# A change to a kernel

A Trainium2 kernel in Tile. Each change is traced through the code before it is run; then its result is given, and at the end why.

## The inputs

From the reference program:

~~~python
D_MODEL = 2048
BATCH = 1
SEQ = 256
DEPTH = 1
D_MIX = D_MODEL
D_SSM = D_MIX // 2
D_ATTN = D_MIX - D_SSM
HEAD_DIM = 64
N_HEADS = D_ATTN // HEAD_DIM
SSM_GROUP = 16
N_SSM_GROUPS = D_SSM // SSM_GROUP
SSM_STATE = 64
DILATIONS = ((128, 1), (512, 4), (2048, 16))
D_FF = ((8 * D_MODEL // 3 + 127) // 128) * 128
DT_MIN = 0.001
DT_MAX = 0.1
EPS = 1e-6
NEG_INF = -1e30
_first_inputs = first_inputs
_narrow_inputs = first_inputs
GRID_W = 64
CTX_LEN = 256
NH_A = 8
DK_A = 128
DV_A = 256
QK_A = NH_A * DK_A
V_A = NH_A * DV_A
CONV_W = 3
CHUNK = 64
M_INIT = -1e30
NH_B = 16
NKV_B = 4
HD_B = 128
Q_B = NH_B * HD_B
KV_B = NKV_B * HD_B
ROT_HALF = HD_B // 2
ROPE_THETA = 10000.0
Q_BLOCK = 128
ALPHA = (2 * DEPTH) ** 0.25
BETA = (8 * DEPTH) ** -0.25
KV_WIDTHS = (2 * QK_A, V_A, 4 * NH_A, KV_B, KV_B)
N_KV = 2 * QK_A + V_A + 4 * NH_A + 2 * KV_B
OUT_WIDTHS = (V_A, V_A, Q_B, Q_B, 2 * D_MODEL)
N_IN = N_KV + 2 * V_A + 2 * Q_B + 2 * D_MODEL
_drawn_inputs = setup_inputs
def setup_inputs(seed=0):
    out = dict(first_inputs(seed))
    for name, value in second_inputs(seed + 1).items():
        if name != "x":
            out[name + "_2"] = value
    return out
def setup_inputs(seed=0):
    import zlib
    import numpy as np
    out = dict(_drawn_inputs(seed))
    spreads = {}
    factors = {}
    for name, (base, spread) in spreads.items():
        noise = np.random.default_rng([zlib.crc32(name.encode()), seed]).standard_normal(out[name].shape)
        drawn = base * np.exp(spread * noise) if base else spread * noise
        out[name] = __import__('jax').numpy.asarray(drawn.astype(out[name].dtype))
    for name, factor in factors.items():
        out[name] = (out[name] * factor).astype(out[name].dtype)
    return out
~~~

## The kernel

This version passes the check below. Parts that the changes do not touch are left out, as marked.

~~~python
import math
from itertools import chain
import numpy as np
from concourse import mybir
import concourse.bass as bass
import concourse.tile as tile
F32 = mybir.dt.float32
F32R = mybir.dt.float32r
I32 = mybir.dt.int32
AF = mybir.ActivationFunctionType
OP = mybir.AluOpType
AX = mybir.AxisListType
PSUM = bass.MemoryType.PSUM
DRAM = bass.MemoryType.DRAM
P = 128
# ... lines 16 to 32 left out
class Stream:
    RAW = 3
    HI = 4
    LO = 3
    def __init__(self, K, plan):
        self.K, self.plan = K, plan
        self.off, at = {}, {}
# ... lines 40 to 45 left out
        for p, (name, k0, nk, n0, w) in enumerate(plan or []):
            for u in range(0, nk, 2):
                self.units.append((p, u, min(2, nk - u), w))
# ... lines 49 to 51 left out
    def ask(self, key):
        if self.plan is None:
            self.asked.append(key)
        else:
            assert self.plan[len(self.asked)] == key, (key, self.plan[len(self.asked)])
            self.asked.append(key)
    def load(self, upto):
        K = self.K
# ... lines 60 to 68 left out
    def round(self, upto):
        K = self.K
        while self.nh < min(upto, len(self.units)):
# ... lines 72 to 76 left out
            hi = K.wpool.tile([P, 1024], F32R, tag="whi", name="whi", bufs=self.HI + 1)
            K.nc.scalar.activation(hi[:, :nu * w], raw, AF.Copy)
            self.parts[self.nh] = hi, raw, nu * w
            self.nh += 1
    def split(self, upto):
        K = self.K
        while self.ns < min(upto, len(self.units)):
            hi, raw, n = self.parts[self.ns]
            lo = K.wpool.tile([P, 1024], F32R, tag="wlo", name="wlo", bufs=self.LO + 1)
            K.nc.vector.tensor_sub(lo[:, :n], raw, hi[:, :n].bitcast(F32))
            self.parts[self.ns] = hi, lo
            self.ns += 1
    def unit(self):
        if self.plan is None:
# ... lines 91 to 96 left out
class Core:
    def __init__(self, nc, tc, a, plan):
        self.nc, self.tc, self.a = nc, tc, a
        self.dry = plan is None
# ... lines 101 to 106 left out
    def pools(self, ctx):
        tp = lambda **k: ctx.enter_context(self.tc.tile_pool(**k))
# ... lines 109 to 129 left out
    def ps(self, name="tp", shape=(P, 512)):
        return self.tps.tile(list(shape), F32, tag="tp", name=name)
    def defer(self, ticks, fn):
        self.later.append([self.now + ticks, fn])
# ... lines 134 to 168 left out
    def gemm(self, form, name, kts, n0, w, xT, evac, early=False):
# ... lines 170 to 172 left out
        while i < nK:
            ks = kts[i:i + (2 if early and i < 4 else 4)]
            self.stream.ask((name, ks[0], len(ks), n0, w))
            for u0 in range(0, len(ks), 2):
                hi, lo = self.stream.unit()
                for j in range(min(2, len(ks) - u0)):
                    xh, xl = xT[ks[u0 + j]]
                    first, last = i == 0, i == nK - 1
                    wh, wl = hi[:, j * w:(j + 1) * w], lo[:, j * w:(j + 1) * w]
                    if form == "B":
                        for t in range(2):
                            ts = slice(t * 128, t * 128 + 128)
# ... lines 185 to 187 left out
                            nc.tensor.matmul(o, xl[:, ts], wh, start=False, stop=last)
                    else:
                        for n in range(w // 128):
                            ns = slice(n * 128, n * 128 + 128)
                            o = acc[:, n // 2, n % 2 * 256:n % 2 * 256 + 256]
                            sk = dict(skip_group_check=True)
                            nc.tensor.matmul(o, wh[:, ns], xh, start=first and n % 2 == 0, stop=False, **sk)
                            nc.tensor.matmul(o, wh[:, ns], xl, start=False, stop=False, **sk)
                            nc.tensor.matmul(o, wl[:, ns], xh, start=False, stop=last, **sk)
# ... lines 197 to 208 left out
    def to_xT(self, src, kts, xT, gain=None):
        nc = self.nc
        for i in range(0, len(kts), 2):
            pair = kts[i:i + 2]
            p = self.ps("tr")
            for j, kt in enumerate(pair):
# ... lines 215 to 217 left out
            if gain is None and len(pair) == 2:
                hi, lo = xT[pair[0]].two
                p3 = p[:].rearrange("p (a b) -> p a b", a=2)
                nc.scalar.activation(hi, p3, AF.Copy)
                nc.vector.tensor_sub(lo, p3, hi.bitcast(F32))
                continue
            pj = lambda j: p[:, j * 256:j * 256 + 256]
            for j, kt in enumerate(pair):
                nc.scalar.activation(xT[kt][0], pj(j), AF.Copy, scale=gain(kt) if gain else 1.0)
            for j, kt in enumerate(pair):
                hi, lo = xT[kt]
                if gain is None:
                    nc.vector.tensor_sub(lo, pj(j), hi.bitcast(F32))
                else:
                    nc.vector.scalar_tensor_tensor(lo, pj(j), gain(kt), hi.bitcast(F32), op0=OP.mult, op1=OP.subtract)
# ... lines 233 to 246 left out
class Norm:
    def __init__(self, K, name, n):
        self.K, self.name = K, name
        self.ss = K.s(name + "ss", (P, 2, n), bufs=1)
    def add(self, t, i, x):
        j = self.K.m4("junk", (P, 512))
        self.K.nc.scalar.activation(j[:], x, AF.Square, accum_out=self.ss[:, t, i:i + 1])
    def mean(self, width):
        K, v = self.K, self.K.nc.vector
# ... lines 256 to 260 left out
        K, m = self.K, self.mean(width)
        return K.rsqrt(m[:], (P, 2), self.name + "r")
def ffn(K, w, xT, rstd, h, finished, before_last=None):
# ... lines 264 to 269 left out
    def gate_up(b):
        start, width = blocks[b]
        G[b] = K.new_xT(8, "gT")
        for c0, cw in chunks(width):
# ... lines 274 to 276 left out
            def ev_gate(acc):
                for t in range(2):
                    nc.scalar.activation(sg[:, t, :cw], acc[:, t, :cw], AF.Silu, scale=rstd()[:, t:t + 1])
# ... lines 280 to 283 left out
            K.gemm("B", w + "_w_gate", kx, n0, cw, xT, ev_gate, early=w == "ffn1" and n0 == 0)
            K.gemm("B", w + "_w_up", kx, n0, cw, xT, ev_up)
# ... lines 286 to 289 left out
    def down(b):
        k0, nk = blocks[b][0] // 128, blocks[b][1] // 128
        for i, (n0, nw) in enumerate(chunks(D)):
# ... lines 293 to 298 left out
            K.gemm("B", w + "_w_down", [k0 + k for k in range(nk)], n0, nw, {k0 + k: G[b][k] for k in range(nk)}, ev)
# ... lines 300 to 328 left out
def ssm_prep(K):
# ... lines 330 to 341 left out
    K.mag = K.c("mag", sh)
    K.turn = K.c("turn", sh)
# ... lines 344 to 359 left out
    nc.scalar.activation(c[:], ar[:], AF.Sin, bias=K.halfpi[:], scale=-1.0)
    nc.scalar.activation(s[:], r[:], AF.Sin)
    yield 2400, 2
    nr, ni, den, fr, fi, t = (new() for q in ("nr", "ni", "den", "fr", "fi", "st"))
# ... lines 364 to 366 left out
    v.tensor_mul(den[:], lr[:], lr[:])
    v.tensor_mul(t[:], li[:], li[:])
    v.tensor_add(den[:], den[:], t[:])
    v.reciprocal(den[:], den[:])
    for f, p, q, op in ((fr, nr, ni, OP.add), (fi, ni, nr, OP.subtract)):
# ... lines 372 to 374 left out
        v.tensor_mul(f[:], f[:], den[:])
    yield 3500
    o = K.dram.tile([2, P, 32, 32], F32, name="cfold")
    K.cfold = o
# ... lines 379 to 391 left out
    K.steps = K.t1("steps")
    nc.gpsimd.dma_start(K.steps[:], a["steps"])
    K.rot = K.dram.tile([16, P, 1024], F32, name="rot")
    for jq in range(0, 16, 2):
        fs, phs, es = [], [], []
        for jp in (jq, jq + 1):
            z = K.m4("rf", (P, 2, 2, 256))
            f, ph = z[:, 0], z[:, 1]
            for i in range(2):
                r0 = K.turn[:, 2 * jp + i:2 * jp + i + 1]
                nc.scalar.activation(ph[:, i], K.steps[:], AF.Copy, scale=r0)
# ... lines 403 to 405 left out
            fs.append(f)
            phs.append(ph)
            yield 1300
        for i in range(2):
            e = K.m4("rot", (P, 2, 2, 256))
            nc.scalar.activation(e[:, 0], phs[i][:], AF.Sin, bias=K.halfpi[:], scale=-TWO_PI)
            nc.scalar.activation(e[:, 1], fs[i][:], AF.Sin, scale=TWO_PI)
            nc.gpsimd.dma_start(K.rot[jq + i], e[:].rearrange("p a b c -> p (a b c)"))
            yield 1800
def mod_vectors(K):
    nc = K.nc
    K.cs = K.c("cs", (P, 2, 16))
    nc.gpsimd.dma_start(K.cs[:, 0], K.a["c_x"])
    nc.gpsimd.dma_start(K.cs[:, 1], K.a["c_ctx"])
    yield 0, 4
    nc.scalar.activation(K.cs[:], K.cs[:], AF.Silu)
    K.modT = K.c("modT", (P, 2, 2, 16))
    K.gate = K.dram.tile([1, D], F32, name="gate")
def mod_rows(K, rows, thirds):
    nc, v, a = K.nc, K.nc.vector, K.a
    for third in thirds:
        for half in range(2):
            n0 = third * D + half * 1024
# ... lines 429 to 441 left out
            for kt in range(16):
                fetch(kt + 2)
                w = raws.pop(kt)
                for row in rows:
                    v.scalar_tensor_tensor(accs[row][:], w[:], K.cs[:, row, kt:kt + 1], accs[row][:], op0=OP.mult, op1=OP.add)
                    yield 1130.0, 4 - 2 * len(rows)
            yield 0, 3
            for row in rows:
                acc = accs[row]
                if third < 2:
                    out = K.modT[:, row, third, half * 8:half * 8 + 8]
                    for q in range(0, 8, 4):
                        p = K.ps("mp", (P, 4, P))
                        for b in range(4):
                            nc.tensor.transpose(p[:, b], acc[:, (q + b) * 128:(q + b) * 128 + 128], K.ident[:])
                        v.tensor_reduce(out[:, q:q + 4], p[:], axis=AX.X, op=OP.add)
                        yield 600
                    if third:
                        v.tensor_scalar(out, out, 1.0, None, op0=OP.add)
                else:
                    g = K.m4("grow")
                    for q in range(2):
                        p = K.ps("mp")
                        nc.tensor.matmul(p[0:1, :], K.ones[:, 0:1], acc[:, q * 512:q * 512 + 512], start=True, stop=True)
                        nc.scalar.activation(g[0:1, q * 512:q * 512 + 512], p[0:1, :], AF.Copy)
                    nc.gpsimd.dma_start(K.gate[:, half * 1024:half * 1024 + 1024], g[0:1, :])
            yield 300
def layer_stats(K, x, name):
    v = K.nc.vector
    st = K.s(name + "st", (P, 4, 6), bufs=2)
    mv = K.s(name + "mv", (P, 2), bufs=2)
    e = K.s(name + "e", (P, 1), bufs=2)
    for q in range(4):
        v.bn_stats(st[:, q], x[:, q * 512:q * 512 + 512])
    v.bn_aggr(mv[:], st[:].rearrange("p a b -> p (a b)"))
    v.tensor_scalar(e[:], mv[:, 1:2], EPS, None, op0=OP.add)
    return mv, K.rsqrt(e[:], (P, 1), name + "q")
def ctx_norm(K):
    nc, v = K.nc, K.nc.vector
    K.cnorm = K.dram.tile([2, P, D], F32, name="cnorm")
    for t in range(2):
        x = K.b8("ctx")
        nc.gpsimd.dma_start(x[:], K.a["ctx"][t * 128:t * 128 + 128, :])
        yield 0, 3
        mv, r = layer_stats(K, x, "cn")
        yield 3500
        v.tensor_scalar(x[:], x[:], mv[:, 0:1], r[:], op0=OP.subtract, op1=OP.mult)
        nc.gpsimd.dma_start(K.cnorm[t], x[:])
        yield 1200
def token_row(K, r, name):
    nc = K.nc
    p = K.ps("row")
    for t in range(2):
        nc.tensor.transpose(p[:, t * 128:t * 128 + 128], r[:, t:t + 1].to_broadcast([P, P]), K.ident[:])
    row = K.s(name, (P, 256), bufs=1)
    nc.vector.tensor_copy(row[:], p[:, :256])
    return row
class TokenSquares:
    def __init__(self, K, name):
        self.K, self.name = K, name
        self.sum = None
    def add(self, x):
        K = self.K
        sq = K.t1("sq")
        K.nc.scalar.activation(sq[:], x, AF.Square)
        if self.sum is None:
            self.sum = sq
        else:
            K.nc.gpsimd.tensor_add(self.sum[:], self.sum[:], sq[:])
    def done(self, width):
        K, nc = self.K, self.K.nc
        p = K.ps("ssp")
        for t in range(2):
            nc.tensor.matmul(p[:, t:t + 1], self.sum[:, t * 128:t * 128 + 128], K.ones[:, 0:1], start=True, stop=True)
        m = K.s(self.name + "ms", (P, 2), bufs=1)
        nc.vector.tensor_scalar(m[:], p[:, 0:2], 1.0 / width, EPS, op0=OP.mult, op1=OP.add)
        return K.rsqrt(m[:], (P, 2), self.name + "r")
def ssm_states(K, uT):
    nc, v, a = K.nc, K.nc.vector, K.a
    B, C, E = {}, {}, {}
    def fetch(jp):
        if jp >= 16:
            return
        if jp % 2 == 0:
            kt = jp // 2
            B[kt] = K.t1("sB", (P, 2, 128))
            nc.gpsimd.dma_start(B[kt][:], a["s_b"][kt])
            C[kt] = K.t1("sC", (P, 2, 4, 32))
            for i in range(2):
# ... lines 531 to 565 stand in the diff
        for ri in range(2):
# ... lines 567 to 586 stand in the diff
    yT.update(K.new_xT(8, "yT"))
    for k in range(8):
        nc.scalar.activation(uT[:, k], uT[:, k], AF.Gelu_apprx_tanh)
        nc.scalar.activation(yT[k][0], uT[:, k], AF.Copy)
        v.tensor_sub(yT[k][1], uT[:, k], yT[k][0].bitcast(F32))
        if k % 2:
            yield 700
def attend1(K, qT, kT, vt, mix, sq):
# ... lines 595 to 618 stand in the diff
        for e in range(2):
            p = K.ps("apt")
            for i in range(3):
                o = slice(i * 128, i * 128 + 128)
                nc.tensor.transpose(p[:, o], s[:, e, o], K.ident[:])
            nc.scalar.activation(PT[kt][:, e], p[:, :384], AF.Copy)
    def out(kt):
        x = PT.pop(kt)
        p = K.ps("ao")
        for s in range(2):
            for e in range(2):
                h = slice(128 * kt + 64 * e, 128 * kt + 64 * e + 64)
                o = p[64 * e:64 * e + 64]
                if s == 0:
                    nc.tensor.matmul(o[:, :256], vt[:, 0, h], x[:, e, 0:256], start=True, stop=False, skip_group_check=True)
                else:
                    nc.tensor.matmul(o[:, 128:256], vt[:, 1, h], x[:, e, 256:384], start=False, stop=True,
                                     skip_group_check=True)
        hi, lo = mix[kt]
        g = K.gain_attn[:, kt:kt + 1]
        nc.scalar.activation(hi, p[:, :256], AF.Copy, scale=g)
        v.scalar_tensor_tensor(lo, p[:, :256], g, hi.bitcast(F32), op0=OP.mult, op1=OP.subtract)
        sq.add(p[:, :256])
    for kt in range(10):
        if kt < 8:
            S[kt] = K.m4("aS", (P, 2, 384))
            yield from scores(kt, 0)
        if 0 <= kt - 2 < 8:
            out(kt - 2)
            yield 350, 0 if kt < 8 else 2
        if kt < 8:
            yield from scores(kt, 1)
        if 0 <= kt - 1 < 8:
            turn(kt - 1)
            yield 0, 0 if kt < 7 else 2
def conv(K, acc, kts, y, scale):
    nc, v = K.nc, K.nc.vector
    for n, kt in enumerate(kts):
        x = acc[:, n // 2, n % 2 * 256:n % 2 * 256 + 256]
        w = lambda j: K.convw[:, j, kt:kt + 1]
        nc.scalar.activation(y[:, n], x, AF.Identity, scale=w(1), bias=w(3))
        v.scalar_tensor_tensor(y[:, n, 1:256], x[:, 0:255], w(0), y[:, n, 1:256], op0=OP.mult, op1=OP.add)
        v.scalar_tensor_tensor(y[:, n, 0:255], x[:, 1:256], w(2), y[:, n, 0:255], op0=OP.mult, op1=OP.add)
        yield 800
    nc.scalar.activation(y, y, AF.Silu)
    if scale:
        v.tensor_scalar(y, y, scale, None, op0=OP.mult)
    yield 700
DK = 128.0 ** -0.5
def ctx_columns(K, xT):
    nc, v = K.nc, K.nc.vector
    kx = list(range(16))
    K.ck = K.dram.tile([2, P, 1024], F32, name="ck")
    K.cv = K.dram.tile([2, P, 2048], F32, name="cv")
    K.cb = K.dram.tile([2, P, 1056], F32, name="cb")
    tasks = []
    for i in range(2):
        def after(acc, i=i):
            y = K.m4("cky", (P, 4, 256))
            yield from conv(K, acc, [8 + 4 * i + n for n in range(4)], y[:], DK)
            yield 0, 2
            z = K.m4("ckt", (P, 2, 512))
            for t in range(2):
                p = K.ps("ckp")
                for n in range(4):
                    nc.tensor.transpose(p[:, n * 128:n * 128 + 128], y[:, n, t * 128:t * 128 + 128], K.ident[:])
                nc.scalar.activation(z[:, t], p[:], AF.Copy)
                nc.gpsimd.dma_start(K.ck[t, :, i * 512:i * 512 + 512], z[:, t])
                yield 300
        def ev(acc):
            tasks.append(K.spawn(after(acc), first=True))
        K.gemm("T", "w_in_2", kx, 1024 + 512 * i, 512, xT, ev)
    def keep(dst, n0, w):
        def ev(acc):
            z = K.m4("ckeep", (P, 2, 512))
            nc.scalar.activation(z[:, :, :w], acc[:, :, :w], AF.Copy)
            for t in range(2):
                nc.gpsimd.dma_start(dst[t, :, n0:n0 + w], z[:, t, :w])
        return ev
    for n0 in range(0, 2048, 512):
        K.gemm("B", "w_in_2", kx, 2048 + n0, 512, xT, keep(K.cv, n0, 512))
    for n0, w in ((0, 288), (288, 256)):
        K.gemm("B", "w_in_2", kx, 4096 + n0, w, xT, keep(K.cb, n0, w))
    K.finish(*tasks)
def ctx_values(K, xT):
    nc = K.nc
    def ev(acc):
        z = K.m4("ckeep", (P, 2, 512))
        nc.scalar.activation(z[:], acc[:], AF.Copy)
        for t in range(2):
            nc.gpsimd.dma_start(K.cb[t, :, 544:1056], z[:, t])
    K.gemm("B", "w_in_2", list(range(16)), 4096 + 544, 512, xT, ev)
def ctx_again(K, xT):
    nc, v = K.nc, K.nc.vector
    for q in range(4):
# ... lines 714 to 718 left out
        for k in range(4):
            hi, lo = xT[4 * q + k]
            nc.scalar.activation(hi, x[:, k], AF.Copy)
            v.tensor_sub(lo, x[:, k], hi.bitcast(F32))
        yield 1300
def next_norm(K, h, gain, name, xT, R, spill=None):
    N = Norm(K, name, 4)
    def fin(i):
        c = slice(i * 512, i * 512 + 512)
        for t in range(2):
            N.add(t, i, h[t][:, c])
            if spill is not None:
# ... lines 731 to 740 left out
    K.ident = K.c("ident", (P, P))
# ... lines 742 to 744 left out
    K.gain = lambda i: (lambda kt: g[:, i, kt:kt + 1])
def constants1(K):
    nc, a = K.nc, K.a
    yield 0, 6
    for name, shape in (("ones", (P, 1)), ("mask1", (P, 384)), ("halfpi", (P, 1)), ("ssd", (P, 8)), ("glub", (P, 8)),
# ... lines 750 to 753 left out
def block1(K):
# ... lines 755 to 758 left out
    for n in range(4):
        for t in range(2):
            c = slice(n * 512, n * 512 + 512)
# ... lines 762 to 777 left out
    K.share = 1060.0
    early = [K.spawn(chain(constants1(K), mod_vectors(K), ctx_norm(K), ssm_prep(K), mod_rows(K, (0, 1), (0, 1))))]
    K.hspill = K.dram.tile([2, P, D], F32, name="hspill")
# ... lines 781 to 783 left out
    K.share = 1600.0
    r2 = R["n2"]
    K.defer(5, lambda: R.update(rb=token_row(K, r2, "rb")))
    uT, qT, kT = (K.b8(n, (P, 8, 256)) for n in ("uT", "qT", "kT"))
# ... lines 788 to 795 left out
    for dst, n0 in ((uT, 3072), (qT, 0), (kT, 1024)):
        for i in range(2):
            K.gemm("T", "w_in", kx, n0 + 512 * i, 512, xT2, keepT(dst, i))
        if dst is uT:
            ssm = K.spawn(ssm_states(K, uT))
    cT = {}
    K.cuT = K.dram.tile([P, 16, 256], F32, name="cuT")
# ... lines 803 to 807 left out
    def ctx_turn(x, k0):
        p = K.ps("tr")
# ... lines 810 to 812 left out
                nc.tensor.transpose(p[:, o:o + 128], x[:, t, (k0 % 4 + j) * 128:(k0 % 4 + j) * 128 + 128], K.ident[:])
        x2 = affine(K, p, k0, 1, cT)
        nc.gpsimd.dma_start(K.cuT[:, k0:k0 + 2, :], x2[:])
    def ctx_half(q, x):
        cT.update({8 * q + k: z for k, z in K.new_xT(8, "cT").items()})
        for z in range(2):
            for k in range(2):
                k0 = 8 * q + 4 * z + 2 * k
                K.defer(2 * z + k, lambda y=x[z], k0=k0: ctx_turn(y, k0))
    for i in range(2):
        def ev(acc):
            for t in range(2):
                nc.scalar.activation(vt[:, t, i * 512:i * 512 + 512], acc[:, t], AF.Copy, scale=r2[:, t:t + 1])
        if i == 1:
            cu = [ctx_load(z) for z in range(2)]
            K.defer(3, lambda: ctx_half(0, cu))
            K.defer(5, lambda: cu.extend(ctx_load(2 + z) for z in range(2)))
        K.gemm("B", "w_in", kx, 2048 + 512 * i, 512, xT2, ev)
    K.flush()
    ctx_half(1, cu[2:])
    mixA = K.new_xT(8, "mixA")
    sqA = TokenSquares(K, "sqA")
    att = K.spawn(attend1(K, qT, kT, vt, mixA, sqA), first=True)
    ctx_columns(K, cT)
    K.flush()
    K.finish(att)
    rA = sqA.done(1024)
    h = [K.b8(f"h{t}") for t in range(2)]
    for t in range(2):
        nc.sync.dma_start(h[t][:], K.hspill[t])
    def add_to_h(rr, n0):
        def ev(acc):
            for t in range(2):
                o = h[t][:, n0:n0 + 512]
                v.scalar_tensor_tensor(o, acc[:, t], rr[:, t:t + 1], o, op0=OP.mult, op1=OP.add)
        return ev
    shift = {8 + k: x for k, x in mixA.items()}
    def attn_half(chunk):
        K.gemm("B", "w_out", [8 + k for k in range(8)], 512 * chunk, 512, shift, add_to_h(rA, 512 * chunk))
    attn_half(0)
    K.finish(ssm)
    yT = {}
    gl = K.spawn(ssm_gelu(K, uT, yT))
    attn_half(1)
    K.finish(gl)
    mixS = K.new_xT(8, "mixS")
    sqS = TokenSquares(K, "sqS")
    def glu_out(acc, i):
        for n in range(4):
            kt = 4 * i + n
            sg = K.t1("sg1")
            nc.scalar.activation(sg[:], acc[:, n // 2, n % 2 * 256:n % 2 * 256 + 256], AF.Sigmoid,
                                 bias=K.glub[:, kt:kt + 1])
            v.tensor_mul(uT[:, kt], uT[:, kt], sg[:])
            hi, lo = mixS[kt]
            g = K.gain_ssm[:, kt:kt + 1]
            nc.scalar.activation(hi, uT[:, kt], AF.Copy, scale=g)
            v.scalar_tensor_tensor(lo, uT[:, kt], g, hi.bitcast(F32), op0=OP.mult, op1=OP.subtract)
            sqS.add(uT[:, kt])
            yield 800
    tasks = []
    for i in range(2):
        def ev(acc):
            tasks.append(K.spawn(glu_out(acc, i), first=True))
        K.gemm("T", "ssm_w_glu", list(range(8)), 512 * i, 512, yT, ev)
    attn_half(2)
    attn_half(3)
    K.finish(*tasks)
    rS = sqS.done(1024)
    xT3 = {}
    fin = next_norm(K, h, K.gain(2), "n3", xT3, R)
    for i, n0 in enumerate(range(0, D, 512)):
        def ev(acc):
            add_to_h(rS, n0)(acc)
            fin(i)
        K.gemm("B", "w_out", list(range(8)), n0, 512, mixS, ev)
    return h, xT3, R
def affine(K, p, kt, row, dst):
    hi, lo = dst[kt].two
    x = K.t2("aff", (P, 2, 256))
# ... lines 893 to 899 stand in the diff
ALPHA = 2.0 ** 0.25
def log_sigmoid(K, x, sh, out):
    v = K.nc.vector
    y, t, p = (K.s("ls" + q, sh, bufs=1) for q in "ytp")
    v.scalar_tensor_tensor(t[:], x, -1.0, x, op0=OP.mult, op1=OP.min)
    exp_exact(K, t[:], sh, "e", y[:])
    yield 3000
    v.tensor_scalar(t[:], y[:], 2.0, None, op0=OP.add)
    v.reciprocal(t[:], t[:])
    v.tensor_mul(y[:], y[:], t[:])
    v.tensor_mul(t[:], y[:], y[:])
    v.tensor_scalar(p[:], t[:], 1.0 / 15, None, op0=OP.mult)
    for k in (13, 11, 9, 7, 5, 3):
        v.scalar_tensor_tensor(p[:], p[:], 1.0 / k, t[:], op0=OP.add, op1=OP.mult)
    v.scalar_tensor_tensor(p[:], p[:], 1.0, y[:], op0=OP.add, op1=OP.mult)
    v.tensor_scalar(t[:], x, 0.0, None, op0=OP.min)
    v.scalar_tensor_tensor(out, p[:], -2.0, t[:], op0=OP.mult, op1=OP.add)
def gate_rows(K, raw, m0):
    nc, v = K.nc, K.nc.vector
    g = K.s("gg", (P, 2, 32), bufs=1)
    v.tensor_tensor(g[:], raw, K.bif[:, None, :].to_broadcast([P, 2, 32]), op=OP.add)
    g5 = g[:].rearrange("p t (d k h) -> p t d k h", d=2, k=2)
    f, lf = K.s("gf", (P, 2, 2, 8), bufs=1), K.s("glf", (P, 2, 2, 8), bufs=1)
    ig = K.s("gi", (P, 2, 2, 8), bufs=1)
    for t in range(2):
        v.tensor_copy(f[:, t], g5[:, t, :, 1, :])
        v.tensor_copy(ig[:, t], g5[:, t, :, 0, :])
    flat = lambda z: z[:].rearrange("p t d h -> p (t d h)")
    yield from log_sigmoid(K, flat(f), (P, 32), flat(lf))
    yield 3000, 3
    z = K.m4("growi", (8, 4, 256))
    rows = z[:, 0:2], z[:, 2:4]
    for src, dst in ((lf, rows[0]), (ig, rows[1])):
        for d in range(2):
            p = K.ps("gp")
            for t in range(2):
                nc.tensor.transpose(p[0:8, t * 128:t * 128 + 128], src[:, t, d, :], K.ident[:])
            v.tensor_copy(dst[:, d, :], p[0:8, :256])
    yield 1200
    z = K.m4("growb", (8, 4, 256))
    b, a, M = z[:, 0:2], rows[1], z[:, 2:4]
    one = K.ones[0:8, 0:1].to_broadcast([8, 256])
    for d in range(2):
        x = (lambda z: z[:, 0, :]) if d == 0 else (lambda z: z[:, 1, ::-1])
        v.tensor_tensor_scan(x(b), one, x(rows[0]), 0.0, op0=OP.mult, op1=OP.add)
        v.tensor_sub(a[:, d, :], a[:, d, :], b[:, d, :])
        v.tensor_tensor_scan(x(M), one, x(a), -3e38, op0=OP.mult, op1=OP.max)
        if m0 is not None:
            v.tensor_scalar(M[:, d, :], M[:, d, :], m0[:, d:d + 1], None, op0=OP.max)
    K.gr = b, a, M
    yield 3500
def rows_to_cols(K, rows, name):
    nc = K.nc
    out = K.s(name, (P, 2, 2, 8), bufs=1)
    p = K.ps("rc")
    for t in range(2):
        for d in range(2):
            o = (t * 2 + d) * 8
            nc.tensor.transpose(p[:, o:o + 8], rows[:, d, t * 128:t * 128 + 128], K.ident[0:8, 0:8])
    nc.vector.tensor_copy(out[:].rearrange("p t d h -> p (t d h)"), p[:, :32])
    return out
def ctx_post(K):
    nc, v = K.nc, K.nc.vector
    raw = K.s("craw", (P, 2, 32), bufs=1)
    for t in range(2):
        nc.gpsimd.dma_start(raw[:, t], K.cb[t, :, 0:32])
    yield 0, 2
    yield from gate_rows(K, raw[:], None)
    b, a, M = K.gr
    K.m0 = K.c("m0", (8, 2))
    nx = K.s("cnx", (8, 2), bufs=1)
    w = K.t2("cw", (8, 2, 256))
    for d, end in ((0, 255), (1, 0)):
        v.tensor_add(K.m0[:, d:d + 1], b[:, d, end:end + 1], M[:, d, end:end + 1])
        v.tensor_scalar(nx[:, d:d + 1], M[:, d, end:end + 1], -1.0, None, op0=OP.mult)
        nc.scalar.activation(w[:, d], a[:, d], AF.Exp, bias=nx[:, d:d + 1])
    yield 400, 2
    wT = rows_to_cols(K, w, "cwT")
    K.m0c = K.c("m0c", (P, 2, 8))
    p = K.ps("m0p")
# ... lines 980 to 982 left out
    K.C0 = K.dram.tile([8, P, 2, 257], F32, name="C0")
    for h in range(8):
# ... lines 985 to 994 left out
        if h % 4 == 0:
            nc.scalar.activation(kh[:], k[:], AF.Copy)
# ... lines 997 to 999 left out
        for d in range(2):
            yh, yl = (K.t2(n, (P, 2, 258), F32R) for n in ("cph", "cpl"))
            for t in range(2):
                nc.scalar.activation(yh[:, t], x[:, t], AF.Copy, scale=wT[:, t, d, h:h + 1])
# ... lines 1004 to 1008 left out
            p = K.ps("cp")
            hs = slice(h % 4 * 128, h % 4 * 128 + 128)
            for t in range(2):
                for i, (l, r) in enumerate(((kh, yh), (kh, yl), (kl, yh))):
                    nc.tensor.matmul(p[:, :258], l[:, t, hs], r[:, t], start=t + i == 0, stop=t + i == 3)
            o = K.t2("cpo", (P, 257))
            nc.scalar.activation(o[:], p[:, :257], AF.Copy)
# ... lines 1016 to 1020 left out
    K.kbT = K.dram.tile([P, 4, 256], F32, name="kbT")
# ... lines 1022 to 1033 left out
def rope(K, x, cs, out):
    v = K.nc.vector
    tmp = K.m4("rt", (P, 2, 512))
    for t in range(2):
        b4 = lambda z: z[:, t][:, None, :].to_broadcast([P, 4, 128])
        h4 = lambda z: z[:, t].rearrange("p (h e) -> p h e", h=4)
        v.tensor_tensor(h4(out), h4(x), b4(cs[0]), op=OP.mult)
        y = x[:, t].rearrange("p (h b s e) -> p h b s e", h=4, b=2, s=2)
        z = tmp[:, t].rearrange("p (h b s e) -> p h b s e", h=4, b=2, s=2)
        w = cs[1][:, t].rearrange("p (b s e) -> p b s e", b=2, s=2)
# ... lines 1044 to 1047 left out
def key_norm(K, x, cs, outT, n0):
# ... lines 1049 to 1052 left out
    if cs is None:
        v.tensor_tensor(y[:].rearrange("p t (h e) -> p (t h) e", h=4), x[:].rearrange("p t (h e) -> p (t h) e", h=4),
                        K.knw[:, None, :].to_broadcast([P, 8, 128]), op=OP.mult)
    else:
        rope(K, x, cs, y)
# ... lines 1058 to 1060 left out
    for hp in range(2):
        p = K.ps("kt")
# ... lines 1063 to 1067 left out
        nc.scalar.activation(outT[:, 2 * hp:2 * hp + 2, n0:n0 + 256], p[:].rearrange("p (h t) -> p h t", h=2), AF.Copy)
    yield 0
def query_prep(K, c, x, qT):
# ... lines 1071 to 1080 left out
    for hp in range(2):
        p = K.ps("qt")
# ... lines 1083 to 1088 left out
        nc.scalar.activation(qT[:, g:g + 2, :], p[:].rearrange("p (h t) -> p h t", h=2), AF.Copy)
        yield 0
def attend2(K, lane, lanes, qT, kT, va):
    nc, v = K.nc, K.nc.vector
    def parts(x, hi, lo):
        nc.scalar.activation(hi, x, AF.Copy)
        v.tensor_sub(lo, x, hi.bitcast(F32))
    for g in range(lane, 4, lanes):
        O = K.m4("o2", (P, 2, 512))
        kk = K.m4("k2", (P, 2, 512), F32R)
        parts(kT[:, g, :], kk[:, 0], kk[:, 1])
        yield 700
        for hh in range(4):
            h = 4 * g + hh
            Pm = K.m4("P2", (P, 2, 512))
            mx, den = K.s("mx2", (P, 2)), K.s("den2", (P, 2))
            qh, ql = (K.t1(n, (P, 256), F32R) for n in ("q2h", "q2l"))
            parts(qT[h // 8][:, h % 8, :], qh[:], ql[:])
            yield 350, 2
            for t in range(2):
                p = K.ps("s2")
                for i, (l, r) in enumerate(((qh, 0), (qh, 1), (ql, 0))):
                    nc.tensor.matmul(p[:], l[:, t * 128:t * 128 + 128], kk[:, r], start=i == 0, stop=i == 2)
                v.tensor_reduce(mx[:, t:t + 1], p[:], axis=AX.X, op=OP.max)
                v.tensor_mul(mx[:, t:t + 1], mx[:, t:t + 1], K.qs[:, 1, t, h:h + 1])
                nc.scalar.activation(Pm[:, t], p[:], AF.Exp, bias=mx[:, t:t + 1], scale=K.qs[:, 0, t, h:h + 1],
                                     accum_out=den[:, t:t + 1])
                yield 700
            yield 0, 2
            v.reciprocal(den[:], den[:])
            PT = K.m4("PT2", (P, 2, 512))
            for t in range(2):
                p = K.ps("pt2")
                for s in range(4):
                    nc.tensor.transpose(p[:, s * 128:s * 128 + 128], Pm[:, t, s * 128:s * 128 + 128], K.ident[:])
                if t:
                    nc.scalar.activation(PT[:, t], p[:], AF.Copy)
# ... lines 1126 to 1129 left out
            for t in range(2):
                p = K.ps("o2p")
# ... lines 1132 to 1134 left out
                v.tensor_scalar(O[:, t, hh * 128:hh * 128 + 128], p[:, :128], den[:, t:t + 1], None, op0=OP.mult)
# ... lines 1136 to 1138 left out
def mlstm_gates(K, raw):
# ... lines 1140 to 1145 left out
    nc.scalar.activation(w[:], w[:], AF.Exp)
# ... lines 1147 to 1150 left out
    K.pick = K.c("pick", (8, 8), F32R)
# ... lines 1152 to 1154 left out
    K.mg = nM, aT, emT
    yield 100
def mlstm(K, qT, kT):
# ... lines 1158 to 1169 left out
    def scores(h):
        W, qi = K.m4("mW", (P, 2, 384)), K.t2("mqi", (P, 2, 256))
        m = K.ps("mM", (P, 2, 256))
        sel = K.pick[:, h:h + 1].to_broadcast([8, P])
        for i in range(2):
            nc.tensor.matmul(m[:].rearrange("p d t -> p (d t)"), sel, nM[:, i], start=i == 0, stop=i == 1)
        for d in range(2):
            for s, (o, t0, n) in enumerate(PARTS[d]):
                v.tensor_scalar(W[:, d, o:o + n], m[:, d, t0:t0 + n], aT[:, s, d, h:h + 1], 0.0, op0=OP.add, op1=OP.min)
            nc.scalar.activation(W[:, d], W[:, d], AF.Exp)
            for s, (o, t0, n) in enumerate(PARTS[d]):
                od = o + 128 * s - t0
                blk = W[:, d, od:od + 128]
                f = 1 - 2 * d
                nc.gpsimd.affine_select(out=blk, in_=blk, pattern=[[f, 128]], base=0, channel_multiplier=-f,
                                        compare_op=OP.is_ge, fill=0.0)
            nc.scalar.activation(qi[:, d], m[:, d], AF.Exp, bias=K.m0c[:, d, h:h + 1])
            v.tensor_mul(qi[:, d], qi[:, d], qT[:, h, :])
            yield 900, 1
        p = K.ps("mS", (P, 2, 256))
        for s in range(2):
            nc.tensor.matmul(p[:, s], kT[:, h, s * 128:s * 128 + 128], qT[:, h, :], start=s == 0, stop=True,
                             skip_group_check=True)
        for d in range(2):
            for s, (o, t0, n) in enumerate(PARTS[d]):
                v.tensor_tensor(W[:, d, o:o + n], W[:, d, o:o + n], p[:, s, t0:t0 + n], op=OP.mult)
        yield 1050
        hold.append((W, qi))
    def rest(h, W, qi, x):
        H = K.t2("mH", (P, 2, 256))
        for d in range(2):
            for t in range(2):
                p = K.ps("mN")
# ... lines 1203 to 1206 left out
                ls.append((qi[:, d, t * 128:t * 128 + 128], 2 + d))
                for i, (l, r) in enumerate(ls):
# ... lines 1209 to 1220 left out
        for t in range(2):
            j = K.t1("mj")
            nc.scalar.activation(j[:], H[:, t], AF.Square, accum_out=ss[:, t:t + 1])
# ... lines 1224 to 1232 left out
    for h in range(9):
        if h < 8:
            yield from scores(h)
# ... lines 1236 to 1247 left out
    K.qs = K.c("qs", (P, 2, 2, 16))
# ... lines 1249 to 1251 left out
    K.ropeq, K.ropek = (tab[:, 0], tab[:, 1]), (tab[:, 2], tab[:, 3])
# ... lines 1253 to 1268 left out
def block2(K, h, R):
    nc, v, a = K.nc, K.nc.vector, K.a
    kx = list(range(16))
    uT = K.new_xT(16, "uT2")
# ... lines 1273 to 1275 left out
    def normed(q):
        for k0 in (4 * q, 4 * q + 2):
            p = K.ps("tr")
# ... lines 1279 to 1282 left out
            affine(K, p, k0, 0, uT)
    def norm(q):
        for t in range(2):
            c = slice(q * 512, q * 512 + 512)
# ... lines 1287 to 1293 left out
    qT = [K.b8("q2T", (P, 8, 256)) for _ in range(2)]
    kT, va = K.b8("k2T", (P, 4, 512)), K.b8("v2", (P, 4, 512))
    nc.gpsimd.dma_start(kT[:, :, 0:256], K.kbT[:])
# ... lines 1297 to 1301 left out
    def ev_a(acc):
        v.tensor_copy(ifx[:], acc[:, :, 0:32])
        nc.scalar.activation(kraw[:, :, 0:256], acc[:, :, 32:288], AF.Copy)
    def ev_b(acc):
        nc.scalar.activation(kraw[:, :, 256:512], acc[:, :, :256], AF.Copy)
        tasks.append(K.spawn(key_norm(K, kraw, K.ropek, kT, 256)))
    def ev_c(acc):
        nc.scalar.activation(va[:, 2:4], acc[:], AF.Copy)
    for (n0, w), ev in (((0, 288), ev_a), ((288, 256), ev_b), ((544, 512), ev_c)):
        K.gemm("B", "w_in_2", kx, NIF + n0, w, uT, ev)
    for c in range(4):
        def ev(acc):
            x = K.m4("qraw", (P, 2, 512))
            nc.scalar.activation(x[:], acc[:], AF.Copy)
            tasks.append(K.spawn(query_prep(K, c, x, qT[c // 2])))
        K.gemm("B", "w_in_2", kx, NQB + 512 * c, 512, uT, ev)
    K.o2 = K.dram.tile([2, P, D], F32, name="o2")
    K.share = 1500.0
    mk, mq = K.b8("mk", (P, 8, 256)), K.b8("mq", (P, 8, 256))
    def ev_conv(dst, kt0):
        def ev(acc):
            y = dst[:, kt0 % 8:kt0 % 8 + 4, :]
            convs.append(K.spawn(conv(K, acc, [kt0 + n for n in range(4)], y, DK if dst is mk else None), first=True))
# ... lines 1325 to 1327 left out
    for i, (dst, kt0) in enumerate(((mk, 8), (mk, 12), (mq, 0), (mq, 4))):
        K.gemm("T", "w_in_2", kx, 128 * kt0, 512, uT, ev_conv(dst, kt0))
        if i == 0:
            K.finish(*tasks)
            att = [K.spawn(attend2(K, l, 2, qT, kT, va)) for l in range(2)]
            gts = K.spawn(mlstm_gates(K, ifx[:]))
    K.mv = K.dram.tile([2, P, D], F32, name="mv")
    for n0 in range(0, D, 512):
        def ev(acc):
            z = K.m4("ckeep", (P, 2, 512))
            nc.scalar.activation(z[:], acc[:], AF.Copy)
            for t in range(2):
                nc.gpsimd.dma_start(K.mv[t, :, n0:n0 + 512], z[:, t])
        K.gemm("B", "w_in_2", kx, NV + n0, 512, uT, ev)
    K.finish(*convs)
    K.finish(gts)
    K.hn = K.dram.tile([2, P, D], F32, name="hn")
# ... lines 1345 to 1351 left out
    for n0 in range(0, D, 512):
# ... lines 1353 to 1357 left out
        def ev(acc):
            th = K.m4("th", (P, 2, 512))
            for t in range(2):
                nc.scalar.activation(th[:, t], acc[:, t], AF.Tanh, scale=0.5)
# ... lines 1362 to 1364 left out
        K.gemm("B", "w_in_2", kx, NZB + n0, 512, uT, ev)
    K.mb = K.dram.tile([2, P, D], F32, name="mb")
    for n0 in range(0, D, 512):
        th = K.m4("thg", (P, 2, 512))
        def ev_g(acc):
            for t in range(2):
                nc.scalar.activation(th[:, t], acc[:, t], AF.Tanh, scale=0.5)
# ... lines 1372 to 1375 left out
        K.gemm("B", "w_in_2", kx, NGB + n0, 512, uT, ev_g)
        K.gemm("B", "w_branch_b_2", kx, n0, 512, ybT, ev_w)
    tg = [K.b8("tg", (P, 2, 1024)) for _ in range(2)]
    for i, n0 in enumerate(range(0, D, 512)):
        def ev(acc):
            for t in range(2):
                nc.scalar.activation(tg[i // 2][:, t, i % 2 * 512:i % 2 * 512 + 512], acc[:, t], AF.Tanh, scale=0.5)
        K.gemm("B", "w_in_2", kx, NGA + n0, 512, uT, ev)
    K.finish(*ml)
    yaT = {}
    for n0 in range(0, D, 512):
# ... lines 1387 to 1389 left out
        def ev_o(acc):
            th = K.m4("th", (P, 2, 512))
            for t in range(2):
                nc.scalar.activation(th[:, t], acc[:, t], AF.Tanh, scale=0.5)
            v.scalar_tensor_tensor(hn[:], th[:], 1.0, hn[:], op0=OP.add, op1=OP.mult)
        def ev_z(acc):
            th = K.m4("th", (P, 2, 512))
            for t in range(2):
                nc.scalar.activation(th[:, t], acc[:, t], AF.Tanh, scale=0.5)
# ... lines 1399 to 1401 left out
        K.gemm("B", "w_in_2", kx, NOA + n0, 512, uT, ev_o)
        K.gemm("B", "w_in_2", kx, NZA + n0, 512, uT, ev_z)
# ... lines 1404 to 1407 left out
    for i, n0 in enumerate(range(0, D, 512)):
# ... lines 1409 to 1418 left out
        K.gemm("B", "w_branch_a_2", kx, n0, 512, yaT, ev)
# ... lines 1420 to 1438 left out
    for n0, w in chunks(1536) + [(1536, 256), (1792, 256)]:
        def ev(acc):
            c = slice(n0, n0 + w)
# ... lines 1442 to 1449 left out
        K.gemm("B", "w_out_2", kx, n0, w, mT, ev)
# ... lines 1451 to 1460 left out
    p = K.ps("co")
# ... lines 1462 to 1465 left out
    for n0, w in chunks(D):
        c = slice(n0, n0 + w)
        for t in range(2):
            p = K.ps("fo")
# ... lines 1470 to 1472 left out
def last_norm(K, h, R):
    nc, v = K.nc, K.nc.vector
    N = Norm(K, "n4", 4)
    K.x1 = K.dram.tile([2, P, D], F32, name="x1")
# ... lines 1477 to 1480 left out
    def fin(i):
        c = slice(i * 512, i * 512 + 512)
# ... lines 1483 to 1498 left out
def program(K):
    from contextlib import ExitStack
    with ExitStack() as ctx:
# ... lines 1502 to 1504 left out
        K.share = 1100.0
# ... lines 1506 to 1508 left out
        def before_last():
            K.finish(post)
            again.append(K.spawn(ctx_again(K, R["cT"])))
# ... lines 1512 to 1519 left out
def pack(plan,W):
    out={}; seen=set()
    for key in plan:
        if key in seen: continue
        seen.add(key); n,k0,nk,n0,w=key
        out.setdefault(n,[]).append(W[n][k0*128:(k0+nk)*128,n0:n0+w].reshape(nk,128,w).transpose(1,0,2).reshape(-1))
    return {"w_"+n:np.concatenate(v) for n,v in out.items()}
def small(I):
# ... lines 1528 to 1533 left out
    a["mask1"]=np.ascontiguousarray(np.concatenate([m[:128,:128],m[128:]],1))
    a["steps"]=np.broadcast_to(np.arange(256,dtype=f),(128,256)).copy(); a["halfpi"]=np.full((128,1),np.pi/2,f)
    a["gains"]=np.ascontiguousarray(np.stack([cols(I[n][0],16) for n in("ffn1_norm","mix_norm","ffn2_norm")],1))
    a["ssd"]=cols(I["ssm_d"][0],8); a["glub"]=cols(I["ssm_b_glu"][0],8)
# ... lines 1538 to 1542 left out
    for n,k in(("s_cre","ssm_c_re"),("s_cim","ssm_c_im")):
        z=np.zeros((2,64,32,2,16),f)
        C=I[k][0].reshape(32,2,16,64)
        for g in range(2): z[g,:,:,g,:]=C[:,g].transpose(2,0,1)
# ... lines 1547 to 1579 left out
def kernel(**inputs):
    import concourse.bacc as bacc
    from concourse.bass_utils import run_bass_kernel_spmd
    I = {k: np.asarray(v) for k, v in inputs.items()}
# ... lines 1584 to 1597 left out
~~~

## The check

Each version is built for the chip and then run in the instruction-level simulator with its race detector on. The run must end, and the outputs must be finite and agree with the reference within bounds. A version can fail by a data race, a semaphore race, a deadlock, NaN or inf, wrong values, a read of memory that it has not written, or a refusal by the build. The simulator fills memory that was never written with NaN and refuses most reads of bytes that still belong to an earlier tile. Tile gives a tile its slot at its first write; tiles of one tag take their slots in the order in which the code first writes them, while other ready work may be reordered; a deadlock over slots is found when the kernel is built.

## Change 1, to the kernel above

~~~diff
--- before.py
+++ after.py
@@ -531,35 +531,33 @@
                 nc.gpsimd.dma_start(C[kt][:, i], K.cfold[i, :, 4 * kt:4 * kt + 4, :])
         E[jp] = K.m4("rot", (P, 2, 2, 256))
         nc.gpsimd.dma_start(E[jp][:].rearrange("p a b c -> p (a b c)"), K.rot[jp])
-    def out(jp, re, im):
-        kt, half = divmod(jp, 2)
+    def out(kt, ws):
         p = K.ps("sy")
-        for ri, s in enumerate((re, im)):
-            for j in range(2):
-                q = 32 * (2 * half + j)
-                nc.tensor.matmul(p[q:q + 32, :256], C[kt][:, ri, 2 * half + j], s[:, j], start=ri == 0, stop=ri == 1,
+        for ri in range(2):
+            for j in range(4):
+                q = 32 * j
+                nc.tensor.matmul(p[q:q + 32, :256], C[kt][:, ri, j], ws[j // 2][:, ri, j % 2], start=ri == 0, stop=ri == 1,
                                  skip_group_check=True)
-        q = slice(64 * half, 64 * half + 64)
-        v.scalar_tensor_tensor(uT[q, kt, :], uT[q, kt, :], K.ssd[q, kt:kt + 1], p[q, :256], op0=OP.mult, op1=OP.add)
+        v.scalar_tensor_tensor(uT[:, kt, :], uT[:, kt, :], K.ssd[:, kt:kt + 1], p[:, :256], op0=OP.mult, op1=OP.add)
     fetch(0)
     yield 0, 2
-    last = None
+    ws = []
     for jp in range(16):
         kt, half = divmod(jp, 2)
         fetch(jp + 1)
         c, e = E[jp][:, 0], E[jp][:, 1]
         w, t = K.m4("ssw", (P, 2, 2, 256)), K.m4("sst", (P, 2, 2, 256))
+        bs = [K.ps("bu", (P, 2, 256)) for j in range(2)]
+        for ri in range(2):
+            for j in range(2):
+                q = 32 * (2 * half + j)
+                nc.tensor.matmul(bs[j][:, ri], B[kt][q:q + 32, ri], uT[q:q + 32, kt, :], start=ri == 0, stop=True,
+                                 skip_group_check=True)
         for j in range(2):
-            b = K.ps("bu", (P, 2, 256))
-            q = 32 * (2 * half + j)
-            for ri in range(2):
-                nc.tensor.matmul(b[:, ri], B[kt][q:q + 32, ri], uT[q:q + 32, kt, :], start=ri == 0, stop=True,
-                                 skip_group_check=True)
+            b = bs[j]
             v.tensor_tensor(w[:, :, j], b[:], c[:, j][:, None, :].to_broadcast([P, 2, 256]), op=OP.mult)
             v.tensor_tensor(t[:, :, j], b[:], e[:, j][:, None, :].to_broadcast([P, 2, 256]), op=OP.mult)
             yield 1200
-        if last is not None:
-            out(*last)
         v.tensor_sub(w[:, 0], w[:, 0], t[:, 1])
         v.tensor_add(w[:, 1], w[:, 1], t[:, 0])
         yield 1500
@@ -567,20 +565,23 @@
             for j in range(2):
                 m = K.mag[:, 2 * jp + j:2 * jp + j + 1].to_broadcast([P, 256])
                 v.tensor_tensor_scan(w[:, ri, j], m, w[:, ri, j], 0.0, op0=OP.mult, op1=OP.add)
-            yield 1200
+            yield 1350
+        if len(ws) == 2:
+            out(kt - 1, ws)
+            ws = []
         v.tensor_tensor(t[:, 0], c, w[:, 0], op=OP.mult)
         v.tensor_tensor(t[:, 1], e, w[:, 0], op=OP.mult)
         yield 1200
         v.tensor_tensor(w[:, 0], e, w[:, 1], op=OP.mult)
         v.tensor_tensor(w[:, 1], c, w[:, 1], op=OP.mult)
         yield 1200
-        nc.gpsimd.tensor_add(t[:, 0], t[:, 0], w[:, 0])
+        nc.gpsimd.tensor_add(w[:, 0], t[:, 0], w[:, 0])
         nc.gpsimd.tensor_sub(w[:, 1], w[:, 1], t[:, 1])
         del E[jp]
-        last = jp, t[:, 0], w[:, 1]
+        ws.append(w)
         yield 100
     yield 0, 3
-    out(*last)
+    out(7, ws)
     yield 300, 2
 def ssm_gelu(K, uT, yT):
     nc, v = K.nc, K.nc.vector
@@ -595,24 +596,26 @@
     nc, v = K.nc, K.nc.vector
     COLS = (slice(0, 128), slice(128, 384))
     S, PT = {}, {}
-    def scores(kt, e):
-        r = slice(64 * e, 64 * e + 64)
+    def scores(kt, t):
         p = K.ps("ap")
-        for t in range(2):
-            nc.tensor.matmul(p[:, COLS[t]], qT[r, kt, t * 128:t * 128 + 128], kT[r, kt, :128 * (t + 1)], start=t == 0,
+        cs, n = COLS[t], 128 * (t + 1)
+        for e in range(2):
+            r = slice(64 * e, 64 * e + 64)
+            nc.tensor.matmul(p[:, e * n:e * n + n], qT[r, kt, t * 128:t * 128 + 128], kT[r, kt, :n], start=e == 0,
                              stop=True, skip_group_check=True)
         mx, den = K.s("amx", (P, 2)), K.s("aden", (P, 2))
-        for t, cs in enumerate(COLS):
-            v.tensor_tensor_reduce(S[kt][:, e, cs], p[:, cs], K.mask1[:, cs], 1.0, -3e38, OP.add, OP.max, mx[:, t:t + 1])
+        for e in range(2):
+            v.tensor_tensor_reduce(S[kt][:, e, cs], p[:, e * n:e * n + n], K.mask1[:, cs], 1.0, -3e38, OP.add, OP.max,
+                                   mx[:, e:e + 1])
         v.tensor_scalar(mx[:], mx[:], -0.125, None, op0=OP.mult)
-        for t, cs in enumerate(COLS):
-            nc.scalar.activation(S[kt][:, e, cs], S[kt][:, e, cs], AF.Exp, bias=mx[:, t:t + 1], scale=0.125,
-                                 accum_out=den[:, t:t + 1])
+        for e in range(2):
+            nc.scalar.activation(S[kt][:, e, cs], S[kt][:, e, cs], AF.Exp, bias=mx[:, e:e + 1], scale=0.125,
+                                 accum_out=den[:, e:e + 1])
         yield 700, 1
         v.reciprocal(den[:], den[:])
-        for t, cs in enumerate(COLS):
-            v.tensor_scalar(S[kt][:, e, cs], S[kt][:, e, cs], den[:, t:t + 1], None, op0=OP.mult)
-        yield 450
+        for e in range(2):
+            nc.scalar.activation(S[kt][:, e, cs], S[kt][:, e, cs], AF.Copy, scale=den[:, e:e + 1])
+        yield 160
     def turn(kt):
         s = S.pop(kt)
         PT[kt] = K.m4("aPT", (P, 2, 384))
@@ -893,7 +896,7 @@
     for j in range(2):
         scale, shift = (K.modT[:, row, i, kt + j:kt + j + 1] for i in (1, 0))
         K.nc.scalar.activation(x[:, j], p[:, j * 256:j * 256 + 256], AF.Identity, scale=scale, bias=shift)
-    K.nc.vector.tensor_copy(hi, x[:])
+    K.nc.scalar.activation(hi, x[:], AF.Copy)
     K.nc.vector.tensor_sub(lo, x[:], hi.bitcast(F32))
     return x
 NQ, NV, NIF, NOA, NZA, NQB, NZB, NGA, NGB = 0, 2048, 4096, 5152, 7200, 9248, 11296, 13344, 15392
~~~

### Trace

1. Hunks in order.
- `out(kt, ws)`: now one call per `kt`, 8 matmuls into one `ps("sy")` tile over all 128 partitions, then one update of `uT[:, kt, :]`.
- Loop head: `last` becomes the list `ws`; two `ps("bu")` tiles `bs` are taken together, and the matmul order becomes `ri` outer, `j` inner.
- The `out` call moves behind the scans and fires when `len(ws) == 2`.
- Tail: `tensor_add` writes `w[:, 0]` in place of `t[:, 0]`; `w` is kept; final call `out(7, ws)`.
- `scores(kt, t)`: one PSUM tile `p` now holds both heads `e` of one query tile `t`; `mx`, `den` are indexed by `e`; the normalising multiply moves to ScalarE.
- `affine`: the copy into `hi` moves from VectorE to ScalarE.

2. `ws` bookkeeping. jp=0: `ws` empty, then `[w0]`. jp=1: length 1, no call, then `[w0, w1]`. jp=2: kt=1, `out(0, [w0, w1])`, reset, `[w2]`. jp=8: kt=4, `out(3, [w6, w7])`. jp=14: kt=7, `out(6, [w12, w13])`, then `[w14]`; jp=15 gives `[w14, w15]`, and `out(7, ws)` takes it. Each `kt` from 0 to 7 is emitted once.

3. Indices in `out`. Before: jp = 2·kt + half, C index and quadrant `2 * half + j`, operand `s[:, j]` with re = `t[:, 0]`, im = `w[:, 1]`. After: j runs 0..3, `ws[j // 2]` is half, `j % 2` is the old j, and `[:, ri]` picks `w[:, 0]` or `w[:, 1]`. For j=3: `C[kt][:, ri, 3]`, `ws[1][:, ri, 1]`, partitions 96..127, the same as half=1, j=1. Does `w[:, 0]` hold the real part? `tensor_add(w[:, 0], t[:, 0], w[:, 0])` writes the sum that went to `t[:, 0]`, output identical to an input; the following `tensor_sub` touches only `w[:, 1]` and `t[:, 1]`, each Q7 core on its own partitions. The values carry over.

4. PSUM bits in `out`. Four `start=True` matmuls go to quadrants 0, 32, 64, 96 of one bank. The Trainium skill, "PSUM — Partial Sum Buffer", states that a first matmul clears bits only on the quadrants it writes and that different column tiles may use one bank together. All four contract over 128 partitions, so they differ in column tile only. The `ri == 1` matmuls find their bits set and add; `p[:, :256]` is fully written before the VectorE read.

5. Does the update of `uT[:, kt]` come before a read that needs the old value? The `bu` matmuls read `uT[q:q + 32, kt, :]` at jp = 2kt and 2kt+1. `out(kt)` is written at jp = 2kt+2, after both, and Tile orders the write after those reads. `ssm_gelu` starts after `K.finish(ssm)`.

6. `bu` matmuls. At jp=0: q=0 into `bs[0]`, q=32 into `bs[1]`; at jp=15: q=64 and q=96. These are different row tiles, alternating, but each has its own tile of 2×256×4 = 2048 bytes, one bank, and both tiles are live. Inside `bs[j]`, ri=0 starts and writes columns 0..255; ri=1 without start finds bits clear on 256..511 and overwrites; both use the same row tile q. The line `bs = [K.ps("bu", ...) for j in range(2)]` closes the bank question here.

7. Slot pressure. At jp=2 before the `out` call the live `m4` tiles are w0, w1, w2, t2, E2, E3, against w1, t1, w2, t2, E2, E3 at the old call: six each. At odd jp, w(jp−1) alone is held. `C[0]` stays until jp=2, when `fetch(3)` has run; `B[2]`, `C[2]` come with `fetch(4)` at jp=3, after the call, so the `t1` count does not rise. Tag `tp` holds two `bu` tiles across one `yield 1200`. The `bufs` of these pools are in lines left out.

8. `scores`: shapes and values. t=0: n=128, e=0 writes `p[:, 0:128]`, e=1 `p[:, 128:256]`. t=1: n=256, `p[:, 0:256]` and `p[:, 256:512]`, ending at 512 fp32, the full bank. `cs` has width 128 and 256, matching n, `mask1[:, cs]` and `S[kt][:, e, cs]`. After `scores(kt, 0)` and `scores(kt, 1)` all of `S[kt]` (2×384) is written, and `turn(kt - 1)` reads it one trip later. e=0 starts and clears the bank on all four quadrants (M=128); e=1 overwrites its own cleared columns. `mx[:, e]` and `den[:, e]` are written for both e before `reciprocal(den[:], den[:])`. In program order the numbers equal the old ones.

9. `scores`: row tiles. Do both matmuls into `p` still come from one row tile? Before, `r = slice(64 * e, 64 * e + 64)` was fixed per call, so both matmuls into a `p` read the same 64 partitions. After, `r` is set inside `for e in range(2)`: the first matmul reads `qT[0:64, kt, ...]` and `kT[0:64, ...]`, the second `qT[64:128, ...]` and `kT[64:128, ...]`. The Trainium skill, "TensorE: Matmul & The Clock Gate", states that the row position comes from the operands' start partition and that matmuls in distinct row groups run concurrently, starting a few ns apart. So these are row tiles 0 and 64, both 64×128, both writing partitions 0..127 of the one bank `p`, back to back on TensorE. The PSUM page states that different row tiles cannot access one bank at the same time, that software must synchronise them, and that a collision is per bank × quadrant even at disjoint columns. What orders the two? Tile gives two TensorE instructions queue order only, which does not cover row tiles; no other engine's instruction or wait stands between them, and `skip_group_check=True` adds no wait. Start and completion in program order do not stop the overlap. The conflict arises at the first call, `scores(0, 0)`, 128 columns each, and in all 16 calls.

10. `attend1.out`, unchanged: the pair over `e` uses `vt[:, s, h]` on 128 partitions with outputs at partitions 0 and 64, which are column tiles, so it is not the case of step 9.

11. ScalarE moves. `activation(S, S, AF.Copy, scale=den[:, e:e + 1])` is SBUF in place with an fp32 `[128,1]` pointer scale, a legal operand for an ACTIVATE; it follows the Exp on the same bytes and the VectorE reciprocal, both tracked by Tile. In `affine`, `activation(hi, x[:], AF.Copy)` reads `x` written by the two Identity activations, and `tensor_sub(lo, ...)` reads `hi` after it; both are tile dependencies, shapes (P, 2, 256) on each side.

12. Weighing. The SSM regrouping, the indices and the engine moves close on printed lines. A slot deadlock rests on unseen pool sizes, and the live counts did not grow. The one fault shown is step 9: two row tiles write one PSUM bank with nothing but queue order between them, on every call and every schedule. The forecast is a PSUM bank conflict at the first `scores` call, reported as a data race.

Verdict before the run: it fails with a data race (chance of passing: 10 in 100).

### Result

The version failed with a data race.

~~~text
PsumBankConflict: PSUM bank conflict (core 0): PE WRITE(ap_7952) and the earlier PE WRITE(ap_7952) both use PSUM bank 6, partitions 0-31, and nothing orders them: the earlier instruction is PE instruction #4813 and engine PE is only synchronized with PE instructions through #4779. PSUM collision: two Tensor Engine matmuls from different row tiles (stationary operands at SBUF partitions 0 and 64, tiling mode 64x128) write the same PSUM bank quadrant (partitions 0-127 and 0-127) without ordering. The PE array runs different row tiles of one tiling mode concurrently; on trn2 this is NRT error 1004 (PSUM_COLLISION) at 4 or more fp32 columns per matmul and silently wrong sums at 1-2 columns.
Prior Instruction I-7953 :  PE Matmult wait:S[DVE_49]>=906 out=[dt.float32@ap_7952_set:[[512, 128], [1, 128]]] in=[dt.float32@kT_5842_set:[[2048, 64], [1, 128]], dt.float32@qT_5841_set:[[2048, 64], [1, 128]]] start_tensor_calc=True stop_tensor_calc=True tile_size=(64, 128) tile_position=(0, 0) 
Current Instruction I-7954 :  PE Matmult out=[dt.float32@ap_7952_set+128:[[512, 128], [1, 128]]] in=[dt.float32@kT_5842_set+131072:[[2048, 64], [1, 128]], dt.float32@qT_5841_set+131072:[[2048, 64], [1, 128]]] start_tensor_calc=False stop_tensor_calc=True tile_size=(64, 128) tile_position=(64, 0)  update:S[PE_49]+=2
~~~

## Trying a fix

Step 9 found this fault. I-7953 at `tile_position=(0, 0)` is the `e=0` matmul; I-7954 at `(64, 0)` and offset `+128` is `e=1` of the `t=0` call. Both write bank 6. Each row tile needs its own `ps("ap")` tile; the grouping by `t` stays.

~~~diff
--- before.py
+++ after.py
@@ -598,13 +598,11 @@
     S, PT = {}, {}
     def scores(kt, t):
-        p = K.ps("ap")
         cs, n = COLS[t], 128 * (t + 1)
+        mx, den = K.s("amx", (P, 2)), K.s("aden", (P, 2))
         for e in range(2):
             r = slice(64 * e, 64 * e + 64)
-            nc.tensor.matmul(p[:, e * n:e * n + n], qT[r, kt, t * 128:t * 128 + 128], kT[r, kt, :n], start=e == 0,
-                             stop=True, skip_group_check=True)
-        mx, den = K.s("amx", (P, 2)), K.s("aden", (P, 2))
-        for e in range(2):
-            v.tensor_tensor_reduce(S[kt][:, e, cs], p[:, e * n:e * n + n], K.mask1[:, cs], 1.0, -3e38, OP.add, OP.max,
+            p = K.ps("ap")
+            nc.tensor.matmul(p[:, :n], qT[r, kt, t * 128:t * 128 + 128], kT[r, kt, :n], start=True, stop=True)
+            v.tensor_tensor_reduce(S[kt][:, e, cs], p[:, :n], K.mask1[:, cs], 1.0, -3e38, OP.add, OP.max,
                                    mx[:, e:e + 1])
         v.tensor_scalar(mx[:], mx[:], -0.125, None, op0=OP.mult)
~~~

Each score matmul now starts its own bank, and a reused slot waits for the VectorE read of the earlier tile. That read is written before the next `ps("ap")` tile, so `scores` never requires two slots at once, though it takes 32 instead of 16 in all. The `bu` pairs already have separate tiles, and `sy` and `ao` use column tiles. A fault hidden behind this one, such as `m4` slots held by `ws`, remains the main risk. Chance of passing: 84 in 100.

The patched version passed the check.

The pass confirms that a `ps("ap")` tile for each head closes the reported bank conflict; the patched version was not run on a chip. The patch cures the fault: the row tiles no longer share a bank. It keeps the grouping by `t` and gives up the change's one tile for both heads, so `scores` takes 32 tiles instead of 16. The other hunks passed together with it.

## Why change 1 failed

The deciding rule is in the Trainium skill, "PSUM — Partial Sum Buffer": different row tiles of one tiling mode must not write one bank × quadrant unsynchronised, even at disjoint columns.

The original kernel also put two matmuls into one `p`, but `r` was fixed per call, so both used one row tile.

A chip would be harmed: the page reports error 1004 from 4 fp32 columns per matmul, and these write 128 or 256 (not run on a chip).

The trace in hindsight. Step 9 decided it.

Step 7, "holds two `bu` tiles across one `yield 1200`", is false: both reads of `bs[0]` precede the first yield, so one tile, `bs[1]`, crosses it. Step 12, "the live counts did not grow", is false for tag `tp`: `bs` takes two `bu` tiles together where the old loop took one at a time. Step 5, "`out(kt)` is written at jp = 2kt+2", is false for kt=7, whose call stands after the loop; the order it argues for holds there too.

Step 7 rested on left-out pool lines, and step 11 on the unprinted shape of `dst[kt].two`. Step 9's remark on `skip_group_check` was a guess, borne out by I-7954 having no wait. The patched version keeps the SSM and ScalarE edits, which settles the slot doubt for the build and simulator only.

To carry over. When a change regroups which matmuls share a PSUM tile, compare the start partitions of their SBUF operands. Matmuls from different row tiles of one tiling mode must not write one bank × quadrant with nothing but queue order between them, even when their columns are disjoint. A PSUM tile for each row tile is one way to keep to this.
